# A change to a kernel

A Trainium2 kernel in Tile for eight cores. Each change is traced through the code before it is run; then its result is given, and at the end why.

## The inputs

From the reference program:

~~~python
D_MODEL = 1024
BATCH = 1
SEQ = 256
DEPTH = 2
N_EVEN = (DEPTH + 1) // 2
N_ODD = DEPTH // 2
EPS = 1e-6
CHUNK = 128
A_WIDTH = D_MODEL // 2
A_HEADS = 8
A_HEAD_DIM = A_WIDTH // A_HEADS
B_WIDTH = D_MODEL // 2
POOL_WINDOWS = (2, 4, 8, 16)
B_GROUPS = len(POOL_WINDOWS)
B_GROUP_DIM = B_WIDTH // B_GROUPS
IN_E = 2 * A_WIDTH + B_WIDTH
MIX_E = A_WIDTH + B_WIDTH
C_WIDTH = D_MODEL
CONV_K = 31
D_FF_DENSE = 2816
N_EXPERTS = 8
TOP_K = 2
D_FF_EXPERT = 3584
kernel_name = "hybrid_gmlp_pool_conformer_moe_trunk"
_drawn_inputs = setup_float32
def setup_float32(seed: int = 0) -> dict:
    key = jax.random.key(0)
    ks = iter(jax.random.split(key, 40))
    f32 = jnp.float32
    def nrm(shape, fan_in):
        return jax.random.normal(next(ks), shape, f32) * (fan_in ** -0.5)
    def gain(shape):
        return 1.0 + 0.05 * jax.random.normal(next(ks), shape, f32)
    def bias(shape):
        return 0.02 * jax.random.normal(next(ks), shape, f32)
    tri = jnp.tril(jnp.ones((CHUNK, CHUNK), f32))
    return {
        "x": jax.random.normal(next(ks), (BATCH, SEQ, D_MODEL), f32),
        "norm_mix_e": gain((N_EVEN, D_MODEL)),
        "w_in_e": nrm((N_EVEN, D_MODEL, IN_E), D_MODEL),
        "sgu_norm": gain((N_EVEN, A_WIDTH)),
        "w_spatial": nrm((N_EVEN, A_HEADS, CHUNK, CHUNK), CHUNK) * tri,
        "b_spatial": gain((N_EVEN, A_HEADS, CHUNK)),
        "w_pool": nrm((N_EVEN, B_GROUPS, B_GROUP_DIM, B_GROUP_DIM), B_GROUP_DIM),
        "pool_scale": gain((N_EVEN, B_WIDTH)),
        "w_out_e": nrm((N_EVEN, MIX_E, D_MODEL), MIX_E),
        "norm_ffn_e": gain((N_EVEN, D_MODEL)),
        "w_gate_d": nrm((N_EVEN, D_MODEL, D_FF_DENSE), D_MODEL),
        "w_up_d": nrm((N_EVEN, D_MODEL, D_FF_DENSE), D_MODEL),
        "w_down_d": nrm((N_EVEN, D_FF_DENSE, D_MODEL), D_FF_DENSE),
        "norm_mix_o": gain((N_ODD, D_MODEL)),
        "w_pw1": nrm((N_ODD, D_MODEL, 2 * C_WIDTH), D_MODEL),
        "b_pw1": bias((N_ODD, 2 * C_WIDTH)),
        "w_dw": nrm((N_ODD, CONV_K, C_WIDTH), CONV_K),
        "b_dw": bias((N_ODD, C_WIDTH)),
        "ln_g": gain((N_ODD, C_WIDTH)),
        "ln_b": bias((N_ODD, C_WIDTH)),
        "w_pw2": nrm((N_ODD, C_WIDTH, D_MODEL), C_WIDTH),
        "b_pw2": bias((N_ODD, D_MODEL)),
        "norm_ffn_o": gain((N_ODD, D_MODEL)),
        "w_router": nrm((N_ODD, D_MODEL, N_EXPERTS), D_MODEL),
        "w_gate_x": nrm((N_ODD, N_EXPERTS, D_MODEL, D_FF_EXPERT), D_MODEL),
        "w_up_x": nrm((N_ODD, N_EXPERTS, D_MODEL, D_FF_EXPERT), D_MODEL),
        "w_down_x": nrm((N_ODD, N_EXPERTS, D_FF_EXPERT, D_MODEL), D_FF_EXPERT),
        "norm_final": gain((D_MODEL,)),
    }
def setup_float32(seed=0):
    import zlib
    import numpy as np
    out = dict(_drawn_inputs(seed))
    spreads = {}
    factors = {'sgu_norm': 2.767, 'ln_b': 4.752, 'b_pw2': 4.061}
    for name, (base, spread) in spreads.items():
        noise = np.random.default_rng([zlib.crc32(name.encode()), seed]).standard_normal(out[name].shape)
        drawn = base * np.exp(spread * noise) if base else spread * noise
        out[name] = __import__('jax').numpy.asarray(drawn.astype(out[name].dtype))
    for name, factor in factors.items():
        out[name] = (out[name] * factor).astype(out[name].dtype)
    return out
def setup_inputs():
    return {k: jnp.asarray(v).astype(jnp.bfloat16) for k, v in setup_float32(0).items()}
~~~

## The kernel

This version passes the check below.

~~~python
import numpy as np
import ml_dtypes
from concourse import mybir
import concourse.bass as bass
BF = mybir.dt.bfloat16
F32 = mybir.dt.float32
I32 = mybir.dt.int32
FH = mybir.dt.float16
ALU = mybir.AluOpType
ACT = mybir.ActivationFunctionType
AX = mybir.AxisListType
ALL8 = ("core_a", "core_b", "hbm")
GROUPS = [list(range(8))]
EPS = 1e-6
WINDOWS = (2, 4, 8, 16)
def input_shard_spec():
    return {
        "sgu_norm": (None, ALL8),
        "w_spatial": (None, ALL8, None, None),
        "b_spatial": (None, ALL8, None),
        "w_out_e": (None, None, ALL8),
        "w_gate_d": (None, None, ALL8),
        "w_up_d": (None, None, ALL8),
        "w_down_d": (None, ALL8, None),
        "w_dw": (None, None, ALL8),
        "b_dw": (None, ALL8),
        "ln_g": (None, ALL8),
        "ln_b": (None, ALL8),
        "w_pw2": (None, None, ALL8),
        "b_pw2": (None, ALL8),
        "w_router": (None, ALL8, None),
        "w_gate_x": (None, ALL8, None, None),
        "w_up_x": (None, ALL8, None, None),
        "w_down_x": (None, ALL8, None, None),
    }
def _tables():
    s = np.arange(256)[:, None]
    t = np.arange(256)[None, :]
    ident = np.eye(128, dtype=np.float32)
    tri = (np.arange(128)[:, None] < np.arange(128)[None, :]).astype(np.float32)
    iota = np.broadcast_to(np.arange(128, dtype=np.float32)[None, :], (128, 128))
    rows = []
    for r in range(8):
        win = WINDOWS[r // 2]
        cnt = np.minimum(t + 1, win).astype(np.float32)
        m = ((s <= t) & (s > t - win)).astype(np.float32) / cnt - np.eye(256, dtype=np.float32)
        rows.append(np.concatenate([m[:128, :128], m[:128, 128:], m[128:, 128:], ident, tri, iota], axis=1))
    tab = np.concatenate(rows, axis=0).astype(np.float16)
    hot = np.zeros((8, 128, 8), np.float32)
    for r in range(8):
        hot[r, :, r] = 1.0
    return tab, hot.reshape(8 * 128, 8)
def kernel(tc, ins, outs):
    nc = tc.nc
    out = outs[0]
    tab_np, hot_np = _tables()
    tab = nc.inline_tensor(tab_np, name="ktab")
    hot = nc.inline_tensor(hot_np, name="khot")
    kid = nc.inline_tensor(np.eye(128, dtype=np.float32).astype(ml_dtypes.bfloat16), name="kid")
    pid = nc.partition_id()
    pools = [
        tc.sbuf_pool(name="sb", bufs=1),
        tc.sbuf_pool(name="wring", bufs=13),
        tc.psum_pool(name="ps", bufs=5),
        tc.psum_pool(name="pt", bufs=2),
        tc.psum_pool(name="pw", bufs=1),
    ]
    sb, ring, psp, ptp, pwp = [p.__enter__() for p in pools]
    BIG = {"esel", "xt", "xT", "ev1", "ev2", "yp", "rsb", "ev4", "ev5", "ht", "yo", "rsx", "fr", "ot"}
    TMP = {"xm2", "rsB", "tgs", "tvs", "rB1D", "rB2D", "rBlD", "mrBD", "h2b", "h2bg", "xsg", "rB1", "rB2", "rBl", "mrB", "hs1", "hs2", "t1_0", "t1_1", "t1_2", "t2", "tg", "tv", "th1", "xc", "mu", "mu2", "var", "rsl", "xm", "h3q", "h4", "h4q"}
    def S(shape, dt, name):
        if name in BIG:
            return sb.tile(shape, dt, name=name, tag="big", bufs=7)
        if name in TMP:
            return sb.tile(shape, dt, name=name, tag="tmp", bufs=9)
        return sb.tile(shape, dt, name=name)
    def PS(name="ps"):
        return psp.tile([128, 512], F32, name="ps")
    def PT(dt=BF):
        return ptp.tile([128, 1024], dt, name="pt")
    sync, act, pool, dve, pe = nc.sync, nc.scalar, nc.gpsimd, nc.vector, nc.tensor
    CAP = 96
    wz = S([128, 512], BF, "wz")
    dve.memset(wz[:], 0.0)
    ones = S([128, 128], BF, "ones")
    dve.memset(ones[:], 1.0)
    onesF = S([128, 1], F32, "onesF")
    dve.memset(onesF[:], 1.0)
    ident = S([128, 128], BF, "ident")
    ident = ident[:]
    onesH = S([128, 128], FH, "onesH")
    pool.memset(onesH[:], 1.0)
    onesM = S([128, 1], FH, "onesM")
    pool.memset(onesM[:], 1.0 / 1024.0)
    prime = S([1, 2], F32, "prime")
    act.activation(prime[:, 0:1], onesF[0:1, :], ACT.Gelu_apprx_tanh)
    wps = pwp.tile([128, 512], F32, name="wps")
    pend = [None]
    def mm(*a, **k):
        pend[0] = pe.matmul(*a, **k)
        return pend[0]
    def warm(n):
        with tc.issue_after(pend[0].ins):
            for _ in range(n):
                pe.matmul(wps[:], wz[:, 0:128], wz[:], start=True, stop=True)
    for _ in range(8):
        mm(wps[:], wz[:, 0:128], wz[:], start=True, stop=True)
    x = ins["x"]
    rowA = S([32, 128], BF, "rowA")
    dve.memset(rowA[:], 0.0)
    rows = S([128, 128], BF, "rows")
    dve.memset(rows[:], 0.0)
    R = {}
    rpos = 0
    def addrows(name, ap, n, q=None):
        nonlocal rpos
        (q or sync).dma_start(out=rows[rpos:rpos + n, :], in_=ap if isinstance(ap, bass.AP) else ap[:])
        R[name] = rpos
        rpos += n
    xt = S([128, 2, 1024], BF, "xt")
    sync.dma_start(out=xt[:, 0, :], in_=x[0, 0:128, :])
    act.dma_start(out=xt[:, 1, :], in_=x[0, 128:256, :])
    rowG = S([8, 128], BF, "rowG")
    sync.dma_start(out=ident, in_=kid[:])
    act.dma_start(out=rowG[:], in_=ins["norm_mix_e"][0].rearrange("(k p) -> k p", p=128))
    win = S([128, 8, 192], BF, "win")
    wsrc = ins["w_in_e"][0].rearrange("(k p) n -> p k n", p=128)
    for i, q in ((1, act), (0, sync), (2, sync)):
        q.dma_start(out=win[:, :, i * 64:(i + 1) * 64], in_=wsrc[:, :, bass.ds(pid * 64 + 512 * i, 64)])
    sync.dma_start(out=rowA[8:9, :], in_=ins["b_spatial"][0])
    sync.dma_start(out=rowA[9:13, :], in_=ins["pool_scale"][0].rearrange("(k p) -> k p", p=128))
    sync.dma_start(out=rowA[13:14, :], in_=ins["norm_ffn_e"][:, bass.ds(pid * 128, 128)])
    cst = S([128, 768], FH, "cst")
    sync.dma_start(out=cst[:], in_=tab[bass.ds(pid * 128, 128), :])
    m00, m01, m11 = cst[:, 0:128], cst[:, 128:256], cst[:, 256:384]
    tri, iota = cst[:, 512:640], cst[:, 640:768]
    wsp = S([128, 128], BF, "wsp")
    sync.dma_start(out=wsp[:], in_=ins["w_spatial"][0, 0])
    gB = S([128, 64], BF, "gB")
    sync.dma_start(out=gB[:], in_=ins["sgu_norm"][0, :].partition_broadcast(128))
    wpl = S([128, 4, 128], BF, "wpl")
    sync.dma_start(out=wpl[:], in_=ins["w_pool"][0].rearrange("g c d -> c g d"))
    wob = S([128, 4, 128], BF, "wob")
    wo = ins["w_out_e"][0]
    sync.dma_start(out=wob[:], in_=wo[512:1024, :].rearrange("(g p) n -> p g n", p=128))
    woA = S([128, 8, 128], FH, "woA")
    woa = S([64, 8, 128], BF, "woa")
    sync.dma_start(out=woa[:], in_=wo[0:512, :].rearrange("(r p) n -> p r n", p=64))
    xs = S([128, 2, 128], BF, "xs")
    sync.dma_start(out=xs[:], in_=x[0].rearrange("(c p) d -> p c d", p=128)[:, :, bass.ds(pid * 128, 128)])
    wgu = [ring.tile([128, 8, 352], BF, name="wblk") for _ in range(2)]
    def vecs(src, n, name):
        ptr = PT()
        pend[0] = pe.transpose(ptr[:, 0:n], src[0:n, :], ident[0:n, 0:n])
        v = S([128, n], F32, name)
        dve.tensor_copy(v[:], ptr[:, 0:n])
        return v
    vG = vecs(rowG, 8, "vG")
    todo = []
    todo.append(lambda: sync.dma_start(out=wgu[0][:], in_=ins["w_gate_d"][0].rearrange("(k p) n -> p k n", p=128)))
    todo.append(lambda: sync.dma_start(out=wgu[1][:], in_=ins["w_up_d"][0].rearrange("(k p) n -> p k n", p=128)))
    gsrc = ins["w_gate_x"][0, 0].rearrange("(k p) f -> p k f", p=128)
    usrc = ins["w_up_x"][0, 0].rearrange("(k p) f -> p k f", p=128)
    dsrc = ins["w_down_x"][0, 0].rearrange("(k p) d -> p k d", p=128)
    gblk, ublk, dblk = [], [], []
    def xload(kind, f, hh):
        def go():
            lst = gblk if kind == "g" else ublk
            if hh == 0:
                lst.append(ring.tile([128, 8, 512], BF, name="wblk"))
            src = gsrc if kind == "g" else usrc
            return sync.dma_start(out=lst[f][:, hh * 4:hh * 4 + 4, :], in_=src[:, hh * 4:hh * 4 + 4, f * 512:(f + 1) * 512])
        return go
    def dload(h, k0, n):
        def go():
            if k0 % 8 == 0:
                dblk.append(ring.tile([128, 8, 512], BF, name="wblk"))
            t = dblk[h * 4 + k0 // 8]
            return sync.dma_start(out=t[:, k0 % 8:k0 % 8 + n, :], in_=dsrc[:, k0:k0 + n, h * 512:(h + 1) * 512])
        return go
    xq = [xload(kk, f, hh) for f in range(7) for kk in ("g", "u") for hh in range(2)]
    xq += [dload(0, k0, 4) for k0 in range(0, 28, 4)]
    xq += [dload(1, k0, 4) for k0 in range(0, 24, 4)] + [dload(1, 24, 2), dload(1, 26, 2)]
    def release(fns, gate):
        for fn in fns:
            d = fn()
            tc.add_manual_dep(d.ins, gate.ins.name, mybir.DependencyInfo(mybir.DependencyClass.Sync, mybir.DependencyReason.DATA), reason="pace")
    def bulk(n, gate):
        release(xq[:n], gate)
        del xq[:n]
    def rsq(v, name):
        y = S([128, 2], F32, name + "y")
        dve.tensor_scalar(y[:].bitcast(I32), v[:].bitcast(I32), -0.5, 1597463007.0, ALU.mult, ALU.add)
        hv = S([128, 2], F32, name + "h")
        dve.tensor_scalar(hv[:], v[:], -0.5, None, ALU.mult)
        for it in range(2):
            t = S([128, 2], F32, f"{name}t{it}")
            yn = S([128, 2], F32, f"{name}n{it}")
            for c in range(2):
                dve.tensor_scalar(t[:, c:c + 1], y[:, c:c + 1], y[:, c:c + 1], hv[:, c:c + 1], ALU.mult, ALU.mult)
            for c in range(2):
                dve.tensor_scalar(yn[:, c:c + 1], t[:, c:c + 1], 1.5, y[:, c:c + 1], ALU.add, ALU.mult)
            y = yn
        return y
    def rs_of(ss, name, scale):
        v = S([128, 2], F32, name + "v")
        dve.tensor_scalar(v[:], ss, scale, EPS, ALU.mult, ALU.add)
        return rsq(v, name)
    def bcast(col, name, pout=None, off=0):
        D = S([128, 2, 128], FH, name + "D")
        for c in range(2):
            dve.tensor_scalar(D[:, c, :], ident, col[:, c:c + 1], None, ALU.mult)
        p = pout if pout is not None else PS()
        for c in range(2):
            mm(p[:, off + c * 128:off + (c + 1) * 128], onesH[:], D[:, c, :], start=True, stop=True)
        return p
    xT = S([128, 8, 256], FH, "xT")
    for k4 in range(2):
        p = PT()
        for k in range(4):
            for c in range(2):
                pend[0] = pe.transpose(p[:, k * 256 + c * 128:k * 256 + (c + 1) * 128], xt[:, c, (k4 * 4 + k) * 128:(k4 * 4 + k + 1) * 128], ident)
        for k in range(4):
            lastev = dve.tensor_scalar(xT[:, k4 * 4 + k, :], p[:, k * 256:(k + 1) * 256], vG[:, k4 * 4 + k:k4 * 4 + k + 1], None, ALU.mult)
    ssx = S([128, 2], F32, "ssx")
    junk = S([128, 1024], BF, "junk")
    junk2 = S([128, 128], BF, "junk2")
    for c in range(2):
        act.activation(junk[:], xt[:, c, :], ACT.Square, scale=1.0 / 32.0, accum_out=ssx[:, c:c + 1])
    rsg = tc.issue_after(lastev.ins)
    rsg.__enter__()
    rs0 = rs_of(ssx[:], "rs0", 1.0)
    identH = S([128, 128], FH, "identH")
    dve.tensor_copy(identH[:], ident)
    identH = identH[:]
    rsg.__exit__(None, None, None)
    uv = S([128, 2, 128], F32, "uv")
    z = S([128, 2, 64], FH, "z")
    ssv = S([128, 2], F32, "ssv")
    for c in range(2):
        p = PS()
        for k in range(8):
            mm(p[:, 0:192], xT[:, k, c * 128:(c + 1) * 128], win[:, k, :], start=(k == 0), stop=(k == 7))
        act.activation(uv[:, c, :], p[:, 0:128], ACT.Gelu_apprx_tanh, scale=rs0[:, c:c + 1])
        dve.tensor_scalar(z[:, c, :], p[:, 128:192], rs0[:, c:c + 1], None, ALU.mult)
        last_ssv = dve.scalar_tensor_tensor(junk2[:, c * 64:(c + 1) * 64], uv[:, c, 64:128], 1.0 / 512.0, uv[:, c, 64:128], ALU.mult, ALU.mult, accum_out=ssv[:, c:c + 1])
    def cast1(dst, src, pattern="R p f -> S p R f", a2a=False, extra=None, after=None):
        douts = [dst] + ([extra[0]] if extra else [])
        with tc.collective(replica_groups=GROUPS, shared_outs=douts, sems=len(douts)) as cc:
            kw = {"rearrange": "R p S f -> S p R f"} if a2a else {"repeat": pattern}
            inc = cc.remote_dma_broadcast_einops(dst, src, remote_sem=cc.sems[0], **kw)
            if extra:
                inc2 = cc.remote_dma_broadcast_einops(extra[0], extra[1], remote_sem=cc.sems[1], repeat="R p f -> S p R f")
            cc.wait_inc(cc.sems[0], inc, acquire=[dst])
            if extra:
                cc.wait_inc(cc.sems[1], inc2, acquire=[extra[0]])
    act.activation(prime[:, 1:2], uv[0:1, 1, 0:1], ACT.Silu)
    vA = vecs(rowA, 32, "vA")
    svall = S([128, 8, 2], F32, "svall")
    cast1(svall[:], ssv[:])
    g_sv = last_ssv
    release(todo, g_sv)
    warm(3)
    ab = S([128, 2, 128], FH, "ab")
    pp = PS()
    mm(pp[:, 0:64], m00, z[:, 0, :], start=True, stop=True)
    mm(pp[:, 64:128], m01, z[:, 0, :], start=True, stop=False)
    mm(pp[:, 64:128], m11, z[:, 1, :], start=False, stop=True)
    warm(4)
    dve.tensor_copy(ab[:, :, 64:128], pp[:, 0:128].rearrange("p (c f) -> p c f", c=2))
    wsm = S([128, 128], BF, "wsm")
    pool.affine_select(out=wsm[:], in_=wsp[:], pattern=[[-1, 128]], compare_op=ALU.is_ge, fill=0.0, base=0, channel_multiplier=1)
    ptr = PT()
    pe.transpose(ptr[:, 0:128], wsm[:], ident)
    wspT = S([128, 128], BF, "wspT")
    dve.tensor_copy(wspT[:], ptr[:, 0:128])
    wobs = S([128, 4, 128], FH, "wobs")
    wplT = S([128, 4, 128], BF, "wplT")
    ptr = PT()
    for g in range(4):
        pe.transpose(ptr[:, g * 128:(g + 1) * 128], wpl[:, g, :], ident)
        act.activation(wobs[:, g, :], wob[:, g, :], ACT.Copy, scale=vA[:, 9 + g:10 + g])
    act.copy(wplT[:].rearrange("p g c -> p (g c)"), ptr[:, 0:512])
    for half in range(2):
        p = PS()
        for j in range(4):
            r = half * 4 + j
            g, h = r // 2, r % 2
            mm(p[64:128, j * 128:(j + 1) * 128], wplT[:, g, h * 64:(h + 1) * 64], wobs[:, g, :], start=True, stop=True)
        act.copy(woA[64:128, half * 4:half * 4 + 4, :].rearrange("p r n -> p (r n)"), p[64:128, :])
    warm(3)
    svs = S([128, 2], F32, "svs")
    dve.tensor_reduce(svs[:], svall[:].rearrange("p r c -> p c r"), axis=AX.X, op=ALU.add)
    rsv = rs_of(svs[:], "rsv", 1.0)
    vn = S([128, 2, 64], FH, "vn")
    pm = PS()
    for c in range(2):
        dve.scalar_tensor_tensor(vn[:, c, :], uv[:, c, 64:128], rsv[:, c:c + 1], gB[:], ALU.mult, ALU.mult)
        mm(pm[:, c * 64:(c + 1) * 64], wspT[:], vn[:, c, :], start=True, stop=True)
    for c in range(2):
        dve.scalar_tensor_tensor(ab[:, c, 0:64], pm[:, c * 64:(c + 1) * 64], vA[:, 8:9], uv[:, c, 0:64], ALU.add, ALU.mult)
    act.copy(woA[0:64].rearrange("p r n -> p (r n)"), woa[:].rearrange("p r n -> p (r n)"))
    abT = S([128, 256], FH, "abT")
    ptr = PT(FH)
    for c in range(2):
        pe.transpose(ptr[:, c * 128:(c + 1) * 128], ab[:, c, :], identH)
    g1 = dve.tensor_copy(abT[:], ptr[:, 0:256])
    ev1 = S([128, 8, 256], FH, "ev1")
    cast1(ev1[:], abT[:])
    xsT = S([128, 256], F32, "xsT")
    xsg = S([128, 256], F32, "xsg")
    with tc.issue_after(g1.ins):
        with tc.issue_after(pend[0].ins):
            ptr = PT()
            for c in range(2):
                pe.transpose(ptr[:, c * 128:(c + 1) * 128], xs[:, c, :], ident)
            dve.tensor_copy(xsT[:], ptr[:, 0:256])
            dve.tensor_scalar(xsg[:], ptr[:, 0:256], vA[:, 13:14], None, ALU.mult)
    warm(5)
    def ld(out_, in_):
        return lambda: sync.dma_start(out=out_, in_=in_)
    rl = []
    def lrow(name, ap, n):
        nonlocal rpos
        rl.append(ld(rows[rpos:rpos + n, :], ap if isinstance(ap, bass.AP) else ap[:]))
        R[name] = rpos
        rpos += n
    rpos = 0
    lrow("gmown", ins["norm_mix_o"][:, bass.ds(pid * 128, 128)], 1)
    lrow("b1", ins["b_pw1"][0].rearrange("(h n) -> h n", h=2)[:, bass.ds(pid * 128, 128)], 2)
    lrow("wdw", ins["w_dw"][0], 31)
    lrow("gfown", ins["norm_ffn_o"][:, bass.ds(pid * 128, 128)], 1)
    lrow("bdw", ins["b_dw"], 1)
    lrow("lng", ins["ln_g"], 1)
    lrow("lnb", ins["ln_b"], 1)
    lrow("bp2", ins["b_pw2"], 1)
    wd = ring.tile([128, 3, 1024], BF, name="wblk")
    wp1 = S([128, 8, 256], BF, "wp1")
    w1src = ins["w_pw1"][0].rearrange("(k p) n -> p k n", p=128)
    wp2 = S([128, 8, 128], BF, "wp2")
    wr = S([128, 8], BF, "wr")
    hotT = S([128, 8], F32, "hotT")
    gfB = S([128, 2, 64], BF, "gfB")
    release(rl, g1)
    p = PS()
    for r in range(8):
        mm(p[:, 0:256], woA[:, r, :], ev1[:, r, :], start=(r == 0), stop=(r == 7))
    h1 = S([128, 256], F32, "h1")
    hb1 = S([128, 256], FH, "hb1")
    dve.scalar_tensor_tensor(hb1[:], p[:, 0:256], vA[:, 13:14], xsg[:], ALU.mult, ALU.add)
    g2h = dve.tensor_tensor(h1[:], p[:, 0:256], xsT[:], ALU.add)
    def own_ss(src, name):
        q = S([128, 256], BF, "hs" + name)
        act.activation(q[:], src, ACT.Square)
        pl = PS()
        for c in range(2):
            mm(pl[:, c:c + 1], q[:, c * 128:(c + 1) * 128], ones[:, 0:1], start=True, stop=True)
        ss = S([128, 2], F32, "ss" + name)
        return ss, act.copy(ss[:], pl[:, 0:2])
    ss1, g2 = own_ss(h1[:], "1")
    ev2 = S([128, 8, 256], FH, "ev2")
    sa1 = S([128, 8, 2], F32, "sa1")
    cast1(ev2[:], hb1[:], extra=(sa1[:], ss1[:]))
    warm(5)
    release([ld(wd[:, 0:2, :], ins["w_down_d"][0, 0:256, :].rearrange("(k p) n -> p k n", p=128)),
             ld(wd[0:96, 2, :], ins["w_down_d"][0, 256:352, :]),
             ld(wp1[:, :, 0:128], w1src[:, :, bass.ds(pid * 128, 128)]),
             ld(wp1[:, :, 128:256], w1src[:, :, bass.ds(pid * 128 + 1024, 128)]),
             ld(wp2[:], ins["w_pw2"][0].rearrange("(k p) n -> p k n", p=128)),
             ld(wr[:], ins["w_router"][0]),
             ld(hotT[:], hot[bass.ds(pid * 128, 128), :]),
             ld(gfB[:], ins["norm_final"][:].rearrange("(h n) -> h n", h=2)[:, bass.ds(pid * 64, 64)].partition_broadcast(128))], g2)
    bulk(3, g2)
    diag = S([128, 31, 128], BF, "diag")
    h1g = S([128, 256], F32, "hs2")
    hb1g = S([128, 1], F32, "hb1g")
    hbd = S([128, 31], F32, "hbd")
    with tc.issue_after(g2h.ins), tc.issue_after(pend[0].ins):
        vec = vecs(rows, 64, "vec")
        def V(name, k=0):
            i = R[name] + k
            return vec[:, i:i + 1]
        dve.tensor_scalar(h1g[:], h1[:], V("gmown"), None, ALU.mult)
        dve.tensor_scalar(hb1g[:], V("b1", 1), 0.5, None, ALU.mult)
        last = dve.tensor_scalar(hbd[:], vec[:, R["wdw"]:R["wdw"] + 31], 0.5, None, ALU.mult)
    def rstd_small(sa, name):
        st = S([128, 2], F32, name + "t")
        first = dve.tensor_reduce(st[:], sa[:].rearrange("p r c -> p c r"), axis=AX.X, op=ALU.add)
        return rs_of(st[:], name + "r", 1.0 / 1024.0), first
    actT = S([128, 3, 256], FH, "actT")
    rs1, first1 = rstd_small(sa1, "rB1")
    with tc.issue_after(g2.ins):
        for k in range(15, 20):
            act.activation(diag[:, k, :], ident, ACT.Copy, scale=hbd[:, k:k + 1])
    for k in range(15):
        dg = pool.tensor_scalar(diag[:, k, :], ident, hbd[:, k:k + 1], None, ALU.mult)
        if k == 0:
            tc.add_manual_dep(dg.ins, first1.ins.name, mybir.DependencyInfo(mybir.DependencyClass.Sync, mybir.DependencyReason.DATA), reason="pace")
    rB1 = S([128, 256], F32, "rB1")
    for f in range(3):
        fs = 128 if f < 2 else 96
        p = PS()
        for part in range(2):
            for k in range(8):
                o = f * 128
                mm(p[0:fs, part * 256:(part + 1) * 256], wgu[part][:, k, o:o + fs], ev2[:, k, :], start=(k == 0), stop=(k == 7))
            if f == 1 and part == 0:
                with tc.issue_after(pend[0].ins):
                    pb1 = bcast(rs1, "rB1")
                act.copy(rB1[:], pb1[:, 0:256])
                fl0()
        def fl(f=f, p=p, fs=fs):
            t1 = S([128, 256], F32, f"t1_{f}")
            dve.tensor_tensor(t1[0:fs], p[0:fs, 0:256], rB1[0:fs], ALU.mult)
            s1 = S([128, 256], FH, f"s1_{f}")
            act.activation(s1[0:fs], t1[0:fs], ACT.Silu)
            dve.tensor_tensor(actT[0:fs, f, :], p[0:fs, 256:512], s1[0:fs], ALU.mult)
        if f == 0:
            fl0 = fl
        else:
            fl()
    yp = S([128, 8, 256], FH, "yp")
    pd = [PS() for _ in range(4)]
    for q in pd:
        mm(q[:], wz[:, 0:128], wz[:], start=True, stop=False, skip_group_check=True)
    for f in range(3):
        fs = 128 if f < 2 else 96
        for dt in range(8):
            mm(pd[dt // 2][:, (dt % 2) * 256:(dt % 2 + 1) * 256], wd[0:fs, f, dt * 128:(dt + 1) * 128], actT[0:fs, f, :], start=False, stop=(f == 2), skip_group_check=True)
    for d2 in range(4):
        if d2 % 2 == 0:
            g3d = dve.tensor_copy(yp[:, d2 * 2:d2 * 2 + 2, :].rearrange("p a t -> p (a t)"), pd[d2][:])
        else:
            g3 = act.copy(yp[:, d2 * 2:d2 * 2 + 2, :].rearrange("p a t -> p (a t)"), pd[d2][:])
    rsb = S([128, 8, 256], FH, "rsb")
    ev4 = S([128, 8, 256], FH, "ev4")
    sa2 = S([128, 8, 2], F32, "sa2")
    ccm = tc.collective(replica_groups=GROUPS, shared_outs=[rsb[:], ev4[:], sa2[:]], sems=3)
    cc = ccm.__enter__()
    i1 = cc.remote_dma_broadcast_einops(rsb[:], yp[:], remote_sem=cc.sems[0], rearrange="R p S f -> S p R f")
    cc.wait_inc(cc.sems[0], i1, acquire=[rsb[:]])
    warm(9)
    bulk(2, g3)
    with tc.issue_after(g3d.ins):
        pass
    with tc.issue_after(g3.ins):
        for k in range(20, 31):
            act.activation(diag[:, k, :], ident, ACT.Copy, scale=hbd[:, k:k + 1])
    p = PS()
    for r in range(8):
        mm(p[:, 0:256], ident, rsb[:, r, :], start=(r == 0), stop=(r == 7))
    t2 = S([128, 256], F32, "t2")
    dve.tensor_tensor(t2[:], p[:, 0:256], rB1[:], ALU.mult)
    h2 = S([128, 256], F32, "h2")
    hb2 = S([128, 256], FH, "hb2")
    dve.scalar_tensor_tensor(hb2[:], t2[:], V("gmown"), h1g[:], ALU.mult, ALU.add)
    g4h = dve.tensor_tensor(h2[:], t2[:], h1[:], ALU.add)
    ss2, g4 = own_ss(h2[:], "2")
    i1 = cc.remote_dma_broadcast_einops(ev4[:], hb2[:], remote_sem=cc.sems[1], repeat="R p f -> S p R f")
    i2 = cc.remote_dma_broadcast_einops(sa2[:], ss2[:], remote_sem=cc.sems[2], repeat="R p f -> S p R f")
    cc.wait_inc(cc.sems[1], i1, acquire=[ev4[:]])
    cc.wait_inc(cc.sems[2], i2, acquire=[sa2[:]])
    warm(4)
    h2b = S([128, 256], F32, "h2b")
    h2bg = S([128, 256], F32, "h2bg")
    with tc.issue_after(g4h.ins):
        dve.tensor_scalar(h2b[:], h2[:], V("bp2"), None, ALU.add)
        dve.tensor_scalar(h2bg[:], h2b[:], V("gfown"), None, ALU.mult)
    bulk(7, g4)
    ccm.__exit__(None, None, None)
    pga, pva = PS(), PS()
    for part in (1, 0):
        for k in range(8):
            mm((pga if part else pva)[:, 0:256], wp1[:, k, part * 128:(part + 1) * 128], ev4[:, k, :], start=(k == 0), stop=(k == 7))
    rs2, _ = rstd_small(sa2, "rB2")
    rB2 = bcast(rs2, "rB2")[:, 0:256]
    tg = S([128, 256], F32, "tg")
    tgs = S([128, 256], F32, "tgs")
    tvs = S([128, 256], F32, "tvs")
    act.copy(tgs[:], pga[:, 0:256])
    act.copy(tvs[:], pva[:, 0:256])
    dve.tensor_tensor(tg[:], tgs[:], rB2, ALU.mult)
    th = S([128, 256], FH, "th")
    act.activation(th[:], tg[:], ACT.Tanh, bias=hb1g[:], scale=0.5)
    tv = S([128, 256], F32, "tv")
    dve.tensor_tensor(tv[:], tvs[:], rB2, ALU.mult)
    dve.tensor_scalar(tv[:], tv[:], V("b1"), None, ALU.add)
    xp = S([128, 288], FH, "xp")
    dve.memset(xp[:, 0:30], 0.0)
    dve.scalar_tensor_tensor(xp[:, 30:286], th[:], 1.0, tv[:], ALU.add, ALU.mult)
    p = PS()
    for k in range(31):
        mm(p[:, 0:256], diag[:, k, :], xp[:, k:k + 256], start=(k == 0), stop=(k == 30))
    xc = S([128, 256], F32, "xc")
    xs1 = S([128, 256], FH, "xs1")
    xs2 = S([128, 256], FH, "xs2")
    dve.tensor_scalar(xs1[:], p[:, 0:256], V("bdw"), None, ALU.add)
    act.activation(xs2[:], p[:, 0:256], ACT.Square, bias=V("bdw"))
    pl = PS()
    for j in range(4):
        mm(pl[:, j:j + 1], (xs1 if j < 2 else xs2)[:, (j % 2) * 128:(j % 2 + 1) * 128], onesM[:], start=True, stop=True)
    stm = S([128, 4], F32, "stm")
    g5 = dve.tensor_copy(stm[:], pl[:, 0:4])
    stall = S([128, 8, 4], F32, "stall")
    ev5 = S([128, 8, 256], FH, "ev5")
    ht = S([128, 8, 2, 128], FH, "ht")
    lgr = S([128, 8, 2, 9], F32, "lgr")
    ccm = tc.collective(replica_groups=GROUPS, shared_outs=[stall[:], ev5[:], ht[:], lgr[:]], sems=4)
    cc = ccm.__enter__()
    i1 = cc.remote_dma_broadcast_einops(stall[:], stm[:], remote_sem=cc.sems[0], repeat="R p f -> S p R f")
    cc.wait_inc(cc.sems[0], i1, acquire=[stall[:]])
    warm(9)
    bulk(3, g5)
    act.activation(xc[:], p[:, 0:256], ACT.Identity, bias=V("bdw"))
    sts = S([128, 4], F32, "sts")
    dve.tensor_reduce(sts[:], stall[:].rearrange("p r c -> p c r"), axis=AX.X, op=ALU.add)
    mu2 = S([128, 2], F32, "mu2")
    mu = sts[:, 0:2]
    dve.tensor_tensor(mu2[:], mu, mu, ALU.mult)
    var = S([128, 2], F32, "var")
    dve.tensor_tensor(var[:], sts[:, 2:4], mu2[:], ALU.subtract)
    dve.tensor_scalar(var[:], var[:], 0.0, EPS, ALU.max, ALU.add)
    Dm = S([128, 2, 128], FH, "mrBD")
    for c in range(2):
        act.activation(Dm[:, c, :], ident, ACT.Copy, scale=sts[:, c:c + 1])
    pb = PS()
    for c in range(2):
        mm(pb[:, c * 128:(c + 1) * 128], onesH[:], Dm[:, c, :], start=True, stop=True)
    warm(3)
    rl_ = rsq(var, "rsl")
    xcm = S([128, 256], F32, "xm")
    dve.tensor_tensor(xcm[:], xc[:], pb[:, 0:256], ALU.subtract)
    Dr = S([128, 2, 128], FH, "rBlD")
    dve.tensor_scalar(Dr[:, 0, :], ident, rl_[:, 0:1], None, ALU.mult)
    dve.tensor_scalar(Dr[:, 1, :], ident, rl_[:, 1:2], None, ALU.mult)
    pb2 = PS()
    for c in range(2):
        mm(pb2[:, c * 128:(c + 1) * 128], onesH[:], Dr[:, c, :], start=True, stop=True)
    xm = S([128, 256], F32, "xm2")
    dve.tensor_tensor(xm[:], xcm[:], pb2[:, 0:256], ALU.mult)
    sl = S([128, 256], FH, "sl")
    g6 = act.activation(sl[:], xm[:], ACT.Silu, bias=V("lnb"), scale=V("lng"))
    i1 = cc.remote_dma_broadcast_einops(ev5[:], sl[:], remote_sem=cc.sems[1], repeat="R p f -> S p R f")
    cc.wait_inc(cc.sems[1], i1, acquire=[ev5[:]])
    warm(8)
    bulk(2, g6)
    p = PS()
    for r in range(8):
        mm(p[:, 0:256], wp2[:, r, :], ev5[:, r, :], start=(r == 0), stop=(r == 7))
    h3 = S([128, 256], F32, "h3")
    hb3 = S([128, 256], FH, "hb3")
    dve.scalar_tensor_tensor(hb3[:], p[:, 0:256], V("gfown"), h2bg[:], ALU.mult, ALU.add)
    dve.tensor_tensor(h3[:], p[:, 0:256], h2b[:], ALU.add)
    h3q = S([128, 256], BF, "h3q")
    act.activation(h3q[:], h3[:], ACT.Square)
    pay = S([128, 2, 128], FH, "pay")
    payl = S([128, 2, 9], F32, "payl")
    ptr = PT(FH)
    pl = PS()
    for c in range(2):
        pend[0] = pe.transpose(ptr[:, c * 128:(c + 1) * 128], hb3[:, c * 128:(c + 1) * 128], identH)
    with tc.issue_after(pend[0].ins):
        for c in range(2):
            mm(pl[:, c * 16:c * 16 + 8], hb3[:, c * 128:(c + 1) * 128], wr[:], start=True, stop=True)
    with tc.issue_after(pend[0].ins):
        for c in range(2):
            mm(pl[:, c * 16 + 8:c * 16 + 9], h3q[:, c * 128:(c + 1) * 128], ones[:, 0:1], start=True, stop=True)
    dve.tensor_copy(pay[:].rearrange("p c d -> p (c d)"), ptr[:, 0:256])
    g7 = act.copy(payl[:], pl[:, 0:32].rearrange("p (c e) -> p c e", c=2)[:, :, 0:9])
    i1 = cc.remote_dma_broadcast_einops(lgr[:].rearrange("p r c e -> p r (c e)"), payl[:].rearrange("p c e -> p (c e)"), remote_sem=cc.sems[2], repeat="R p f -> S p R f")
    i2 = cc.remote_dma_broadcast_einops(ht[:].rearrange("p r c d -> p r (c d)"), pay[:].rearrange("p c d -> p (c d)"), remote_sem=cc.sems[3], repeat="R p f -> S p R f")
    cc.wait_inc(cc.sems[2], i1, acquire=[lgr[:]])
    cc.wait_inc(cc.sems[3], i2, acquire=[ht[:]])
    ccm.__exit__(None, None, None)
    warm(5)
    bulk(len(xq), g7)
    L = S([128, 2, 9], F32, "L")
    dve.tensor_reduce(L[:], lgr[:].rearrange("p r c e -> p c e r"), axis=AX.X, op=ALU.add)
    m8 = S([128, 2, 8], F32, "m8")
    le3 = S([128, 2, 8], F32, "le3")
    le = S([128, 2], F32, "le")
    for c in range(2):
        dve.max(m8[:, c, :], L[:, c, 0:8])
        dve.scalar_tensor_tensor(le3[:, c, :], L[:, c, 0:8], 1.0, hotT[:], ALU.mult, ALU.mult, accum_out=le[:, c:c + 1])
    msk = S([128, 2], F32, "msk")
    mskb = S([128, 2], BF, "mskb")
    is1 = S([128, 2], F32, "is1")
    dve.tensor_tensor(mskb[:], le[:], m8[:, :, 1], ALU.is_ge)
    lmsk = dve.tensor_tensor(msk[:], le[:], m8[:, :, 1], ALU.is_ge)
    pq = PS()
    mm(pq[:, 0:1], tri, mskb[:, 0:1], start=True, stop=True)
    mm(pq[:, 1:2], tri, mskb[:, 1:2], start=True, stop=False)
    mm(pq[:, 1:2], ones[:], mskb[:, 0:1], start=False, stop=True)
    pos = S([128, 2], F32, "pos")
    dve.tensor_copy(pos[:], pq[:, 0:2])
    G = S([128, 2, CAP], FH, "G")
    for c in range(2):
        lG = dve.tensor_scalar(G[:, c, :], iota[:, 0:CAP], pos[:, c:c + 1], msk[:, c:c + 1], ALU.is_equal, ALU.mult)
    xg = S([128, 8, CAP], FH, "xg")
    for r2 in range(2):
        p = PS()
        for j in range(4):
            r = r2 * 4 + j
            for c in range(2):
                mm(p[:, j * CAP:(j + 1) * CAP], ht[:, r, c, :], G[:, c, :], start=(c == 0), stop=(c == 1))
        if r2 == 0:
            lxg = dve.tensor_copy(xg[:, 0:4, :].rearrange("p r s -> p (r s)"), p[:, 0:4 * CAP])
        else:
            act.copy(xg[:, 4:8, :].rearrange("p r s -> p (r s)"), p[:, 0:4 * CAP])
    with tc.issue_after(lxg.ins):
        rs3 = rs_of(L[:, :, 8], "rs3", 1.0 / 1024.0)
        rsw = S([128, 2, 128], FH, "rsw")
        for c in range(2):
            lrw = dve.tensor_scalar(rsw[:, c, :], onesH[:], rs3[:, c:c + 1], None, ALU.mult)
        prs = PS()
        for c in range(2):
            mm(prs[:, 0:CAP], rsw[:, c, :], G[:, c, :], start=(c == 0), stop=(c == 1))
        rsB = S([128, 2, CAP], F32, "rsB")
        dve.tensor_copy(rsB[:, 0, :], prs[:, 0:CAP])
        lrB = dve.tensor_copy(rsB[:, 1, :], prs[:, 0:CAP])
    gat = tc.issue_after(lrB.ins)
    gat.__enter__()
    dve.tensor_tensor(is1[:], le[:], m8[:, :, 0], ALU.is_ge)
    dl = S([128, 2], F32, "dl")
    dve.tensor_tensor(dl[:], m8[:, :, 0], m8[:, :, 1], ALU.subtract)
    dve.tensor_tensor(dl[:], dl[:], rs3[:], ALU.mult)
    tht = S([128, 2], F32, "tht")
    act.activation(tht[:], dl[:], ACT.Tanh, scale=0.5)
    gt = S([128, 2], F32, "gt")
    dve.tensor_scalar(gt[:], tht[:], -0.5, 0.5, ALU.mult, ALU.add)
    dve.tensor_tensor(gt[:], gt[:], msk[:], ALU.mult)
    dve.tensor_tensor(is1[:], is1[:], tht[:], ALU.mult)
    dve.tensor_tensor(gt[:], gt[:], is1[:], ALU.add)
    dve.tensor_tensor(gt[:], gt[:], rs3[:], ALU.mult)
    Gw = S([128, 2, CAP], FH, "Gw")
    for c in range(2):
        dve.tensor_scalar(Gw[:, c, :], iota[:, 0:CAP], pos[:, c:c + 1], gt[:, c:c + 1], ALU.is_equal, ALU.mult)
    St = S([CAP, 256], FH, "St")
    ptr = PT(FH)
    for c in range(2):
        pe.transpose(ptr[0:CAP, c * 128:(c + 1) * 128], Gw[:, c, :], identH)
    dve.tensor_copy(St[:], ptr[0:CAP, 0:256])
    h3b = S([128, 256], FH, "h3b")
    dve.tensor_copy(h3b[:], h3[:])
    esel = S([128, 8, 128], FH, "esel")
    for r in range(8):
        ei = pool.tensor_scalar(esel[:, r, :], ident, hotT[:, r:r + 1], None, ALU.mult)
        if r == 0:
            tc.add_manual_dep(ei.ins, lrB.ins.name, mybir.DependencyInfo(mybir.DependencyClass.Sync, mybir.DependencyReason.DATA), reason="pace")
    gat.__exit__(None, None, None)
    aT = S([128, 28, CAP], FH, "aT")
    for f in range(7):
        for i2 in range(2):
            p = PS()
            for j in range(2):
                for part, blk in ((0, gblk[f]), (1, ublk[f])):
                    o = part * 2 * CAP + j * CAP
                    for k in range(8):
                        fo = (i2 * 2 + j) * 128
                        mm(p[:, o:o + CAP], blk[:, k, fo:fo + 128], xg[:, k, :], start=(k == 0), stop=(k == 7))
            sl2 = sb.tile([128, 2 * CAP], FH, name="sl2", bufs=3)
            tg2 = sb.tile([128, 2 * CAP], F32, name="tg2", bufs=3)
            dve.tensor_tensor(tg2[:], p[:, 0:2 * CAP], rsB[:].rearrange("p a s -> p (a s)"), ALU.mult)
            act.activation(sl2[:], tg2[:], ACT.Silu)
            ft = f * 4 + i2 * 2
            dve.tensor_tensor(aT[:, ft:ft + 2, :].rearrange("p a t -> p (a t)"), p[:, 2 * CAP:4 * CAP], sl2[:], ALU.mult)
    rsxt = S([128, 2, 8, 128], FH, "rsx")
    rsx = [rsxt[:, h] for h in range(2)]
    frt = S([128, 2, 8, 2, 64], FH, "fr")
    fr = [frt[:, h] for h in range(2)]
    yot = S([128, 2, 8, 2, 64], FH, "yo")
    fsr = S([128, 8, 4], F32, "fsr")
    fpay = [S([128, 2, 64], FH, f"fpay{h}") for h in range(2)]
    fst = S([128, 4], F32, "fst")
    ccm = tc.collective(replica_groups=GROUPS, shared_outs=[rsx[0], rsx[1], fr[0], fr[1], fsr[:]], sems=5)
    cc = ccm.__enter__()
    def tail(h, ysb):
        yo = yot[:, h]
        for c in range(2):
            p = PS()
            mm(p[:], h3b[:, c * 128:(c + 1) * 128], esel[:, h * 4:h * 4 + 4, :].rearrange("p r d -> p (r d)"), start=True, stop=False)
            mm(p[:], St[:, c * 128:(c + 1) * 128], ysb[:], start=False, stop=True)
            dst, src = yo[:, :, c, :], p[:].rearrange("p (r d) -> p r d", r=8)
            if c == 0:
                dve.tensor_copy(dst, src)
            else:
                act.copy(dst, src)
        i = cc.remote_dma_broadcast_einops(rsx[h], yo.rearrange("p r c d -> p r (c d)"), remote_sem=cc.sems[h], rearrange="R p S f -> S p R f")
        cc.wait_inc(cc.sems[h], i, acquire=[rsx[h]])
    def tail2(h):
        p = PS()
        for r in range(8):
            mm(p[:, 0:128], ident, rsx[h][:, r, :], start=(r == 0), stop=(r == 7))
        pv = p[:, 0:128].rearrange("p (c d) -> p c d", c=2)
        for c in range(2):
            act.activation(junk[:, (h * 2 + c) * 64:(h * 2 + c + 1) * 64], pv[:, c, :], ACT.Square, accum_out=fst[:, h * 2 + c:h * 2 + c + 1])
        dve.tensor_tensor(fpay[h][:], pv, gfB[:, h:h + 1, :].broadcast_to([128, 2, 64]), ALU.mult)
        if h == 1:
            ist = cc.remote_dma_broadcast_einops(fsr[:], fst[:], remote_sem=cc.sems[4], repeat="R p f -> S p R f")
        i = cc.remote_dma_broadcast_einops(fr[h].rearrange("p r c d -> p r (c d)"), fpay[h][:].rearrange("p c d -> p (c d)"), remote_sem=cc.sems[2 + h], repeat="R p f -> S p R f")
        if h == 1:
            cc.wait_inc(cc.sems[4], ist, acquire=[fsr[:]])
        return i
    ya = PS()
    mm(ya[:], wz[:, 0:128], wz[:], start=True, stop=False, skip_group_check=True)
    for ft in range(28):
        for dt in range(4):
            mm(ya[:, dt * CAP:(dt + 1) * CAP], dblk[ft // 8][:, ft % 8, dt * 128:(dt + 1) * 128], aT[:, ft, :], start=False, stop=(ft == 27), skip_group_check=True)
    yT = S([128, 4, CAP], FH, "yT")
    dve.tensor_copy(yT[:].rearrange("p a s -> p (a s)"), ya[:, 0:4 * CAP])
    ptr = PT(FH)
    for dt in range(4):
        pend[0] = pe.transpose(ptr[0:CAP, dt * 128:(dt + 1) * 128], yT[:, dt, :], identH)
    ysA = S([CAP, 512], FH, "ysA")
    dve.tensor_copy(ysA[:], ptr[0:CAP, 0:512])
    tail(0, ysA)
    yb = PS()
    for ft in range(28):
        mm(yb[0:CAP], aT[:, ft, :], dblk[4 + ft // 8][:, ft % 8, :], start=(ft == 0), stop=(ft == 27))
    ysB = S([CAP, 512], FH, "ysB")
    dve.tensor_copy(ysB[:, 0:256], yb[0:CAP, 0:256])
    act.copy(ysB[:, 256:512], yb[0:CAP, 256:512])
    with tc.issue_after(pend[0].ins):
        i0 = tail2(0)
    tail(1, ysB)
    i1 = tail2(1)
    cc.wait_inc(cc.sems[2], i0, acquire=[fr[0]])
    cc.wait_inc(cc.sems[3], i1, acquire=[fr[1]])
    ccm.__exit__(None, None, None)
    fs_ = S([128, 2], F32, "fs_")
    dve.tensor_reduce(fs_[:], fsr[:].rearrange("p r (h c) -> p c r h", h=2), axis=AX.XY, op=ALU.add)
    fs2 = rs_of(fs_[:], "fs2", 1.0 / 1024.0)
    ot = S([128, 2, 2, 8, 64], BF, "ot")
    for h in range(2):
        dve.tensor_scalar(ot[:, 0, h], fr[h][:, :, 0, :], fs2[:, 0:1], None, ALU.mult)
        act.activation(ot[:, 1, h], fr[h][:, :, 1, :], ACT.Copy, scale=fs2[:, 1:2])
    sync.dma_start(out=out[0, 0:128, :], in_=ot[:, 0].rearrange("p h r d -> p (h r d)"))
    act.dma_start(out=out[0, 128:256, :], in_=ot[:, 1].rearrange("p h r d -> p (h r d)"))
    for p_ in reversed(pools):
        p_.__exit__(None, None, None)
~~~

## The check

Each version is built for the chip and then run in the instruction-level simulator with its race detector on. The run must end, and the outputs must be finite and agree with the reference within bounds. A version can fail by a data race, a semaphore race, a deadlock, NaN or inf, wrong values, a read of memory that it has not written, or a refusal by the build. The simulator fills memory that was never written with NaN and refuses most reads of bytes that still belong to an earlier tile. Tile gives a tile its slot at its first write; tiles of one tag take their slots in the order in which the code first writes them, while other ready work may be reordered; a deadlock over slots is found when the kernel is built.

## Change 1, to the kernel above

~~~diff
--- before.py
+++ after.py
@@ -66,8 +66,8 @@
         tc.psum_pool(name="pw", bufs=1),
     ]
     sb, ring, psp, ptp, pwp = [p.__enter__() for p in pools]
-    BIG = {"esel", "xt", "xT", "ev1", "ev2", "yp", "rsb", "ev4", "ev5", "ht", "yo", "rsx", "fr", "ot"}
-    TMP = {"xm2", "rsB", "tgs", "tvs", "rB1D", "rB2D", "rBlD", "mrBD", "h2b", "h2bg", "xsg", "rB1", "rB2", "rBl", "mrB", "hs1", "hs2", "t1_0", "t1_1", "t1_2", "t2", "tg", "tv", "th1", "xc", "mu", "mu2", "var", "rsl", "xm", "h3q", "h4", "h4q"}
+    BIG = {"ovf", "wgu2", "wd2", "ys2", "esel", "xt", "xT", "ev1", "ev2", "yp", "rsb", "ev4", "ev5", "ht", "yo", "rsx", "fr", "ot"}
+    TMP = {"xg2", "G2", "Gw2", "St2", "rsB2", "tg3", "at3", "xm2", "rsB", "tgs", "tvs", "rB1D", "rB2D", "rBlD", "mrBD", "h2b", "h2bg", "xsg", "rB1", "rB2", "rBl", "mrB", "hs1", "hs2", "t1_0", "t1_1", "t1_2", "t2", "tg", "tv", "th1", "xc", "mu", "mu2", "var", "rsl", "xm", "h3q", "h4", "h4q"}
     def S(shape, dt, name):
         if name in BIG:
             return sb.tile(shape, dt, name=name, tag="big", bufs=7)
@@ -573,7 +573,7 @@
     cc.wait_inc(cc.sems[3], i2, acquire=[ht[:]])
     ccm.__exit__(None, None, None)
     warm(5)
-    bulk(len(xq), g7)
+    bulk(9, g7)
     L = S([128, 2, 9], F32, "L")
     dve.tensor_reduce(L[:], lgr[:].rearrange("p r c e -> p c e r"), axis=AX.X, op=ALU.add)
     m8 = S([128, 2, 8], F32, "m8")
@@ -591,8 +591,11 @@
     mm(pq[:, 0:1], tri, mskb[:, 0:1], start=True, stop=True)
     mm(pq[:, 1:2], tri, mskb[:, 1:2], start=True, stop=False)
     mm(pq[:, 1:2], ones[:], mskb[:, 0:1], start=False, stop=True)
+    mm(pq[:, 4:5], ones[:], mskb[:, 0:1], start=True, stop=False)
+    mm(pq[:, 4:5], ones[:], mskb[:, 1:2], start=False, stop=True)
     pos = S([128, 2], F32, "pos")
     dve.tensor_copy(pos[:], pq[:, 0:2])
+    cnt = S([1, 1], I32, "cnt")
     G = S([128, 2, CAP], FH, "G")
     for c in range(2):
         lG = dve.tensor_scalar(G[:, c, :], iota[:, 0:CAP], pos[:, c:c + 1], msk[:, c:c + 1], ALU.is_equal, ALU.mult)
@@ -607,6 +610,7 @@
             lxg = dve.tensor_copy(xg[:, 0:4, :].rearrange("p r s -> p (r s)"), p[:, 0:4 * CAP])
         else:
             act.copy(xg[:, 4:8, :].rearrange("p r s -> p (r s)"), p[:, 0:4 * CAP])
+    dve.tensor_copy(cnt[:], pq[0:1, 4:5])
     with tc.issue_after(lxg.ins):
         rs3 = rs_of(L[:, :, 8], "rs3", 1.0 / 1024.0)
         rsw = S([128, 2, 128], FH, "rsw")
@@ -648,6 +652,64 @@
         if r == 0:
             tc.add_manual_dep(ei.ins, lrB.ins.name, mybir.DependencyInfo(mybir.DependencyClass.Sync, mybir.DependencyReason.DATA), reason="pace")
     gat.__exit__(None, None, None)
+    ovf = S([128, 2, 1024], FH, "ovf")
+    pool.memset(ovf[:], 0.0)
+    nv = nc.values_load(cnt[:], min_val=0, max_val=256)
+    C2 = 64
+    po2 = S([128, 2], F32, "po2")
+    G2 = S([128, 2, C2], FH, "G2")
+    Gw2 = S([128, 2, C2], FH, "Gw2")
+    xg2 = S([128, 8, C2], FH, "xg2")
+    rsB2 = S([128, C2], F32, "rsB2")
+    St2 = S([C2, 256], FH, "St2")
+    wgu2 = S([128, 2, 8, 128], BF, "wgu2")
+    wd2 = S([128, 1024], BF, "wd2")
+    tg3 = S([128, C2], F32, "tg3")
+    sl3 = S([128, C2], FH, "sl3")
+    at3 = S([128, C2], FH, "at3")
+    ys2 = S([C2, 1024], FH, "ys2")
+    with tc.If(nv > CAP):
+        for base in range(CAP, 256, C2):
+            dve.tensor_scalar(po2[:], pos[:], -float(base), None, ALU.add)
+            for c in range(2):
+                dve.tensor_scalar(G2[:, c, :], iota[:, 0:C2], po2[:, c:c + 1], msk[:, c:c + 1], ALU.is_equal, ALU.mult)
+                dve.tensor_scalar(Gw2[:, c, :], iota[:, 0:C2], po2[:, c:c + 1], gt[:, c:c + 1], ALU.is_equal, ALU.mult)
+            p = PS()
+            for r in range(8):
+                for c in range(2):
+                    mm(p[:, r * C2:(r + 1) * C2], ht[:, r, c, :], G2[:, c, :], start=(c == 0), stop=(c == 1))
+            dve.tensor_copy(xg2[:].rearrange("p r s -> p (r s)"), p[:])
+            p = PS()
+            for c in range(2):
+                mm(p[:, 0:C2], rsw[:, c, :], G2[:, c, :], start=(c == 0), stop=(c == 1))
+            dve.tensor_copy(rsB2[:], p[:, 0:C2])
+            ptr = PT(FH)
+            for c in range(2):
+                pe.transpose(ptr[0:C2, c * 128:(c + 1) * 128], Gw2[:, c, :], identH)
+            dve.tensor_copy(St2[:], ptr[0:C2, 0:256])
+            y0, y1 = PS(), PS()
+            for ft in range(28):
+                sync.dma_start(out=wgu2[:, 0], in_=gsrc[:, :, ft * 128:(ft + 1) * 128])
+                sync.dma_start(out=wgu2[:, 1], in_=usrc[:, :, ft * 128:(ft + 1) * 128])
+                sync.dma_start(out=wd2[:], in_=dsrc[:, ft, :])
+                p = PS()
+                for part in range(2):
+                    for k in range(8):
+                        mm(p[:, part * C2:(part + 1) * C2], wgu2[:, part, k, :], xg2[:, k, :], start=(k == 0), stop=(k == 7))
+                dve.tensor_tensor(tg3[:], p[:, 0:C2], rsB2[:], ALU.mult)
+                act.activation(sl3[:], tg3[:], ACT.Silu)
+                dve.tensor_tensor(at3[:], p[:, C2:2 * C2], sl3[:], ALU.mult)
+                for half, yy in ((0, y0), (1, y1)):
+                    mm(yy[0:C2], at3[:], wd2[:, half * 512:(half + 1) * 512], start=(ft == 0), stop=(ft == 27))
+            dve.tensor_copy(ys2[:, 0:512], y0[0:C2])
+            dve.tensor_copy(ys2[:, 512:1024], y1[0:C2])
+            for c in range(2):
+                for half in range(2):
+                    p = PS()
+                    mm(p[:], St2[:, c * 128:(c + 1) * 128], ys2[:, half * 512:(half + 1) * 512], start=True, stop=True)
+                    o = ovf[:, c, half * 512:(half + 1) * 512]
+                    dve.tensor_tensor(o, p[:], o, ALU.add)
+    bulk(len(xq), g7)
     aT = S([128, 28, CAP], FH, "aT")
     for f in range(7):
         for i2 in range(2):
@@ -679,6 +741,7 @@
         for c in range(2):
             p = PS()
             mm(p[:], h3b[:, c * 128:(c + 1) * 128], esel[:, h * 4:h * 4 + 4, :].rearrange("p r d -> p (r d)"), start=True, stop=False)
+            mm(p[:], identH, ovf[:, c, h * 512:(h + 1) * 512], start=False, stop=False)
             mm(p[:], St[:, c * 128:(c + 1) * 128], ysb[:], start=False, stop=True)
             dst, src = yo[:, :, c, :], p[:].rearrange("p (r d) -> p r d", r=8)
             if c == 0:
~~~

### Trace

1. The hunks in order.
   - Names join `BIG` (tag "big", 7 slots) and `TMP` (tag "tmp", 9 slots).
   - `bulk(len(xq), g7)` becomes `bulk(9, g7)`.
   - Two matmuls write `pq[:, 4:5]`, and `cnt` [1,1] I32 is declared.
   - A DVE copy fills `cnt` from `pq[0:1, 4:5]`.
   - `ovf` is zeroed, `nv` is loaded, and an `If(nv > CAP)` body covers bases 96, 160 and 224. The rest of `xq` is released after it.
   - `tail` gains one matmul that adds `ovf` between its two existing matmuls.

2. Weight ring, tag "wblk", 13 slots. `xq` holds 28 + 7 + 8 = 43 entries. Earlier `bulk` calls take 3 + 2 + 7 + 3 + 2 = 17, and 9 more make 26. Two loads fill one block, so the 13 blocks g0,u0 … g5,u5,g6 are in. With `wgu[0]`, `wgu[1]` and `wd` in front, that is 16 tiles for 13 slots, and the three overflow tiles need the slots of exactly those three. Their readers are the dense FFN matmuls, all before `g7`, so those loads can finish before the If.

3. Could SP block ahead of the If on a slot that only the expert loop frees? The 27th entry is the first half of u6, which needs g0's slot, and g0 is read in the `aT` loop. That entry is now released by the second `bulk(len(xq), g7)`, after the If body, and SP reaches the body's DMAs without that wait. Afterwards u6 and the eight `dblk` tiles take the slots of g0 through u3 and g4, nine blocks freed by trips f = 0 to 4. u6 itself is needed only at f = 6. There is no circular wait, and the remaining 2 + 15 entries keep their order.

4. `pq` accumulation. Columns 0 and 1 are finished when `mm(pq[:, 4:5], ..., start=True` clears the written bits of the bank. The Trainium skill's PSUM page says that such a clear takes bits, not data, so columns 0 and 1 stay right. The second matmul has `start=False` on column 4, whose bit is set, and it adds. All-ones weights put the total count in every partition. The sum is at most 256, exact in fp32 and in the I32 conversion. DVE may read PSUM, and `cnt` lies in SBUF.

5. Does every `cnt` reader follow its write? `dve.tensor_copy(cnt[:], pq[0:1, 4:5])` precedes `nc.values_load(cnt[:], min_val=0, max_val=256)` in code, and both name the tile, so the dependency is tracked. The range matches the two 128-token masks. The body of `values_load` is not printed, so its form is taken as legal.

6. Tag "big": 4096 B per slot. `ovf` is 2·1024·2 = 4096, `wgu2` is 2·8·128·2 = 4096, and `wd2` and `ys2` are 2048. First writes run ht, esel, ovf, wgu2, wd2, ys2. Inside the body these six are live; `ev5` is already dead after the `wp2` matmuls. Seven slots suffice. After it `esel`, `ovf`, `rsx`, `fr`, `yo` are live, then `ot`: six at most.

7. Tag "tmp": 1024 B per slot. `xg2` is 8·64·2 = 1024; the others are smaller. Live in the body: `rsB` (needed by the later `aT` loop), `G2`, `Gw2`, `xg2`, `rsB2`, `St2`, `tg3`, `at3`, eight of nine. `h2bg` and `h3q` were last read before `g7`. No slot cycle.

8. SBUF bytes per partition, tiles rounded up to 32 B. The tagged pools: 13·8192 = 106496, 7·4096 = 28672, 9·1024 = 9216, together 144384. Untagged running totals: through `xs` 14304; through `identH` 17152; through `xsT` 23776; through `gfB` 30240; through `diag` 39808; through the `s1_` tiles 43552; through `xs2` 47552; through `sl` 49024; through `is1` 51520; through `xg` 53472; through `h3b` 55712; `aT`, `sl2`, `tg2` to 64544; through `ysB` 68032; `fs_` and `fs2` to 68288. The old total is 212672. The new untagged tiles `cnt` 32, `po2` 32 and `sl3` 128 make 212864, against 208 KiB = 212992. It fits by 128 B, if the skill's approximate 208 KiB is exact.

9. PSUM banks: ps 5, pt 2, pw 1, unchanged at 8. In the body `y0`, `y1` stay open over 28 trips and `p` rotates through the other three slots. Each has its own bank, so a `start=True` in `p` cannot clear bits of `y0`. Within `p`, the part 0 group of eight ends before part 1 starts. The `xg2` bank is 8·64 = 512 columns, exactly one bank.

10. Body shapes on trip ft = 0, 13 and 27: `gsrc[:, :, ft*128:(ft+1)*128]` is [128,8,128], ending at column 3584, and `dsrc[:, ft, :]` is [128,1024]. `wgu2[:, part, k, :]` gives 128 output rows by 64 columns. `at3` is [128,64], so `yy[0:C2]` gets 64 rows by 512. The last base, 224, reaches position 287, past 255. Rewriting the single `wgu2` on each trip is write-after-read on one tile, which Tile tracks.

11. Does the body leave anything unwritten for later readers? Only `ovf` is read outside, and `pool.memset(ovf[:], 0.0)` is unconditional and writes all 2·1024 columns. Others such as `wd2` are read only inside, after their writes. On an untaken branch `ovf` contributes zero.

12. `tail`: `mm(p[:], identH, ovf[:, c, h * 512:(h + 1) * 512], start=False, stop=False)` has [128,128] stationary and [128,512] moving, both fp16. It sits between a `start=True` matmul covering all 512 columns and the closing one, so it adds. Rows are tokens of chunk c and columns the same half h as `ysb`. The gate is already in `Gw2` through `gt`, as in `Gw`. The scale through `rsB2` uses `rsw`, still live.

13. Could diverging branches disturb the cores' exchange? The previous `ccm.__exit__` stands before the If and the next `__enter__` after it, so no remote send lies inside. A core taking the branch only arrives later. `pend[0]` is overwritten inside the body, but matmuls of the `aT` loop reassign it before any later `issue_after(pend[0].ins)`. The manual edge from `g7` to DMAs after the If crosses the block; how the builder records that is not printed.

14. Forecast. No fault is met. The riskiest new access is u6's load into g0's slot around the conditional, where step 3 found no circular wait. The SBUF margin of 128 B and the unseen handling of tiles first written inside an If are the remaining doubts. The version should pass.

Verdict before the run: it passes the check (chance of passing: 75 in 100).

### Result

The version was refused by the build.

~~~text
ValueError: Not enough space for pool "wring" with 104 kb per partition, max_allocated=0 in MemoryType.SB. There was 103.96875 kb per partition left
Pool allocated at kernel.py:68
~~~

## Trying a fix

The message's 104 kb is the ring's own demand: 13 slots of 8·512·2 = 8192 B, or 106496 B. Its 103.96875 kb is the 106464 B left, so the build is 32 B short. `ring` is not enlarged; the change adds three untagged tiles to `sb`, padded to 32, 32 and 128 B: `cnt`, `po2` and `sl3`. Without these 192 B there were 160 B to spare. Step 8 counted 128 B to spare against an approximate limit. A repair has to return at least 32 B without taking a weight slot. `sl3` is the largest of the three and is needless: its value is read once, by the product that fills `at3`, of the same shape and dtype. Holding the Silu in `at3` and multiplying in place returns 128 B and takes no further "tmp" slot.

~~~diff
--- before.py
+++ after.py
@@ -666,5 +666,4 @@
     wd2 = S([128, 1024], BF, "wd2")
     tg3 = S([128, C2], F32, "tg3")
-    sl3 = S([128, C2], FH, "sl3")
     at3 = S([128, C2], FH, "at3")
     ys2 = S([C2, 1024], FH, "ys2")
@@ -698,6 +697,6 @@
                         mm(p[:, part * C2:(part + 1) * C2], wgu2[:, part, k, :], xg2[:, k, :], start=(k == 0), stop=(k == 7))
                 dve.tensor_tensor(tg3[:], p[:, 0:C2], rsB2[:], ALU.mult)
-                act.activation(sl3[:], tg3[:], ACT.Silu)
-                dve.tensor_tensor(at3[:], p[:, C2:2 * C2], sl3[:], ALU.mult)
+                act.activation(at3[:], tg3[:], ACT.Silu)
+                dve.tensor_tensor(at3[:], p[:, C2:2 * C2], at3[:], ALU.mult)
                 for half, yy in ((0, y0), (1, y1)):
                     mm(yy[0:C2], at3[:], wd2[:, half * 512:(half + 1) * 512], start=(ft == 0), stop=(ft == 27))
~~~

Removing `sl3` turns the shortage of 32 B into 96 B to spare. The in-place product reads and writes the same positions of `at3`, and the next trip's activation must wait for the two matmuls that read `at3`, a dependency Tile tracks. The tag counts stay at eight of nine and six of seven. The remaining risk is a fault that the space refusal hid: `values_load`, tiles first written inside the conditional, or the edge from `g7` across it. Chance of passing: 77 in 100.

The patched version passed the check.

The run confirms that the space refusal was the only fault the check finds. It does not show that any core took the branch, and the patched version was not run on a chip. The patch cures the fault and keeps the whole overflow path. It gives up one overlap: a trip's Silu must now wait for the previous trip's two matmuls on `at3`. Only 96 B stay free, and `po2` is still untagged.

## Why change 1 failed

A pool must fit in the space that the pools allocated before it leave. The message shows this rule at work: "sb" is allocated first, and "wring" gets the rest. A name outside `BIG` and `TMP` has a slot of its own in "sb", so its padded size comes straight out of the ring's room. The new names inside the two sets add nothing, since none exceeds the 4096 B or 1024 B of its slot. Before the change, the smaller number of untagged tiles was all that let the 13 blocks fit.

On a chip. The build refuses this version, so no program exists and nothing reaches a chip.

The trace in hindsight. Step 8 went wrong. It formed the right sum but ended with "It fits by 128 B, if the skill's approximate 208 KiB is exact." A recount gives 68480 B untagged, 106368 B for "sb" and 212864 B with the ring. By the message, the space to share was 212832 B, 160 B below 212992 B. What takes those 160 B is not shown.

The Trainium skill's SBUF page gives the usable space as ≈208 KiB, so a margin of 128 B rested on an approximate figure. The printed code showed 192 B of new untagged tiles going into a budget with only 320 B of apparent room. That called for a much lower chance than 75.

Step 14 then listed this margin as one remaining doubt, when it was the leading risk. The slot counts in steps 3, 6 and 7 hold, and the patched version passed with them unchanged.

To carry over. When a change adds untagged tiles to a pool that already leaves only a few hundred bytes, treat a computed margin smaller than the uncertainty of the approximate SBUF limit as a likely refusal, and check which new names share an existing tag.
